# A change to a kernel

A Trainium2 kernel in raw Bass. Each change is traced through the code before it is run; then its result is given, and at the end why.

## The inputs

From the reference program:

~~~python
D_MODEL = 1024
BATCH = 1
SEQ = 256
DEPTH = 1
HEAD_DIM = 64
N_HEADS_MOBA = 8
N_HEADS_FOX = 8
MOBA_WIDTH = N_HEADS_MOBA * HEAD_DIM
FOX_WIDTH = N_HEADS_FOX * HEAD_DIM
MIX_WIDTH = MOBA_WIDTH + FOX_WIDTH
IN_WIDTH = 3 * MOBA_WIDTH + 3 * FOX_WIDTH + N_HEADS_FOX
MOBA_BLOCK = 256
MOBA_TOPK = 3
MOBA_QCHUNK = 64
FOX_QBLOCK = 128
N_BUCKETS = 32
MAX_DISTANCE = 128
N_MEM = 256
XATTN_HEADS = 4
XATTN_HEAD_DIM = D_MODEL // XATTN_HEADS
PEER_HEADS = 8
PEER_NKEYS = 128
PEER_N_EXPERTS = PEER_NKEYS * PEER_NKEYS
PEER_TOPK = 16
PEER_DKEY = 128
PEER_TOKEN_CHUNK = 128
EPS = 1e-6
NEG_INF = -1e30
kernel_name = "hymba_moba_fox_peer_layer"
_drawn_inputs = setup_inputs
def setup_inputs(seed: int = 0) -> dict:
    key = jax.random.key(seed)
    ks = jax.random.split(key, 24)
    nrm = lambda k, shape, s: jax.random.normal(k, shape, jnp.float32) * s
    gain = lambda k, shape: 1.0 + 0.01 * jax.random.normal(k, shape, jnp.float32)
    L = DEPTH
    return {
        "x": nrm(ks[0], (BATCH, SEQ, D_MODEL), 1.0),
        "mem": nrm(ks[1], (BATCH, N_MEM, D_MODEL), 1.0),
        "norm_mix": gain(ks[2], (L, D_MODEL)),
        "w_in": nrm(ks[3], (L, D_MODEL, IN_WIDTH), D_MODEL ** -0.5),
        "b_forget": 2.0 + 0.1 * jax.random.normal(ks[4], (L, N_HEADS_FOX), jnp.float32),
        "rel_bias": nrm(ks[5], (N_BUCKETS, N_HEADS_MOBA), 0.5),
        "g_moba_out": gain(ks[6], (L, MOBA_WIDTH)),
        "g_fox_out": gain(ks[7], (L, FOX_WIDTH)),
        "w_out": nrm(ks[8], (L, MIX_WIDTH, D_MODEL), MIX_WIDTH ** -0.5),
        "norm_xattn": gain(ks[9], (L, D_MODEL)),
        "norm_mem": gain(ks[10], (L, D_MODEL)),
        "w_xq": nrm(ks[11], (L, D_MODEL, D_MODEL), D_MODEL ** -0.5),
        "w_xk": nrm(ks[12], (L, D_MODEL, D_MODEL), D_MODEL ** -0.5),
        "w_xv": nrm(ks[13], (L, D_MODEL, D_MODEL), D_MODEL ** -0.5),
        "w_xo": nrm(ks[14], (L, D_MODEL, D_MODEL), D_MODEL ** -0.5),
        "norm_ffn": gain(ks[15], (L, D_MODEL)),
        "w_peer_query": nrm(ks[16], (L, D_MODEL, PEER_HEADS * PEER_DKEY), D_MODEL ** -0.5),
        "peer_subkeys_1": nrm(ks[17], (L, PEER_HEADS, PEER_NKEYS, PEER_DKEY // 2), (PEER_DKEY // 2) ** -0.5),
        "peer_subkeys_2": nrm(ks[18], (L, PEER_HEADS, PEER_NKEYS, PEER_DKEY // 2), (PEER_DKEY // 2) ** -0.5),
        "peer_expert_down": nrm(ks[19], (L, PEER_N_EXPERTS, D_MODEL), D_MODEL ** -0.5),
        "peer_expert_up": nrm(ks[20], (L, PEER_N_EXPERTS, D_MODEL), PEER_HEADS ** -0.5),
        "norm_final": gain(ks[21], (D_MODEL,)),
    }
def setup_inputs(seed=0):
    import zlib
    import numpy as np
    out = dict(_drawn_inputs(seed))
    spreads = {}
    factors = {'norm_mix': 3.129,
     'g_moba_out': 5.164,
     'g_fox_out': 5.415,
     'norm_xattn': 8.0,
     'norm_mem': 8.0,
     'norm_ffn': 35.944,
     'norm_final': 30.019}
    for name, (base, spread) in spreads.items():
        noise = np.random.default_rng([zlib.crc32(name.encode()), seed]).standard_normal(out[name].shape)
        drawn = base * np.exp(spread * noise) if base else spread * noise
        out[name] = __import__('jax').numpy.asarray(drawn.astype(out[name].dtype))
    for name, factor in factors.items():
        out[name] = (out[name] * factor).astype(out[name].dtype)
    return out
~~~

## The kernel

This version passes the check below. Parts that the changes do not touch are left out, as marked.

~~~python
import math
from contextlib import ExitStack
import numpy as np
import concourse.bass as bass
from concourse import mybir
P = 128
D = 1024
SEQ = 256
T = SEQ // P
M = 256
KC = D // P
HD = 64
NH = 8
BLK = 512
XH_N, XHD = 4, 256
PH, PK = 8, 16
NKEY = 128
N_BUCKETS, MAX_DISTANCE = 32, 128
EPS = 1e-6
NEG = -1e30
W_SLOTS = 6
MEM_SLOT = 5
HC = BLK // 2
NS = 6
NB = 2
RINGS = ((0, 6), (48, 8), (80, 10), (100, 12))
RING = RINGS[-1][1]
SIDE_END = 148
LAG = 4
SPT = PH * PK
FDIST = 384
# ... lines 32 to 45 left out
def hybrid_layer(nc, A, out, bias_scratch):
    f32, i32, u32, f32r = mybir.dt.float32, mybir.dt.int32, mybir.dt.uint32, mybir.dt.float32r
    ALU, ACT, AX = mybir.AluOpType, mybir.ActivationFunctionType, mybir.AxisListType
# ... lines 49 to 52 left out
    SLOT = dict(zip(blocks, (0, 1, 2, 3, 4, 0, 1, 2, 3, 4, 0, 1, 2, 3, 4, MEM_SLOT)))
    NTH = {key: [k for k in blocks if SLOT[k] == SLOT[key]].index(key) + 1 for key in blocks}
    BEFORE = {key: [k for k in blocks if SLOT[k] == SLOT[key]][NTH[key] - 2] for key in blocks if NTH[key] > 1}
    halves = [(name, b, i) for name, b in blocks if name in ("w_xk", "w_xv", "w_in") for i in range(2)]
    HN = {key: q for q, key in enumerate(halves)}
    def half_job(q):
        name, b, i = halves[q]
        return {"w_xk": ("mK", b, i), "w_xv": ("mV", b, i), "w_in": ("winv" if i == 0 else "wina", b, i)}[name]
    def HN_of(st):
        return HN[({"mK": "w_xk", "mV": "w_xv"}[st[0]], st[1], st[2])]
    def quarters(name, t, i):
        return [(name, t, i, part) for part in range(4)]
    def high(q):
        return [("high", q, 0)] if q < len(halves) else []
    def low(q):
        return [("low", q, 0)] if q < len(halves) else []
    def head(t, h):
        return ([("PT", t, h)], [("S", t, h + 2)] if h + 2 < 2 * NH else [], [("O", t, h - 1)] if h else [])
    def whole_head(t, h):
        return sum(head(t, h), [])
    W_HALVES = 12
# ... lines 74 to 100 left out
    last = quarters(*half_job(len(halves) - 1))
# ... lines 102 to 131 left out
    HURRIED = (("wq", 0, 0), ("sc", 0, 0), ("sc", 0, 1))
    OWN = ("root_x", "rstd_x", "xnorm", "square_p", "root_p", "rstd_p")
    def after_slot(n, products):
        own = []
        for i, (at, st) in enumerate(slots):
            if products and isinstance(at, tuple):
                own += [(i, st + (part,)) for part, when in enumerate(at) if when == n]
            elif products:
                own += [(i, st + (None,))] if at == n else []
            else:
                last = at[-1] if isinstance(at, tuple) else at
                own += [(i, st)] if (last if st[0] in OWN else last + (1 if st in HURRIED else LAG)) == n else []
        own.sort(key=lambda e: (e[1][0] in ("xPT",), e[0]))
        return [st for _, st in own]
    def buffer(n):
        since, size = [r for r in RINGS if r[0] <= n][-1]
        return (n - since) % size
    def users(n):
        return [m for m in range(n) if buffer(m) == buffer(n)]
    FREED_BY = {2: ("wout", 1, 1), 4: ("wout", 1, 0), 6: ("xq", 1, 1), 8: ("xO", 1, XH_N - 1), 10: ("xo", 1, 1)}
    def block_heads(t, b):
        return range(1 if t == 0 and b == 0 else 4 * b, 4 * b + 4)
    TOP = ("keys", "key places", "keys out", "more keys", "more key places", "candidates", "sums", "sum places",
           "sums out", "more sums", "more sum places", "pairs", "ones", "picks", "experts", "gates")
    CHOICE = ("pairs", "ones", "picks", "experts")
    FIRST_TOP = TOP[:8] + tuple("first " + part for part in CHOICE) + TOP[8:11] + tuple(
# ... lines 158 to 168 left out
    def whole(steps, part):
        return [st[:3] for st in steps if len(st) == 3 or st[3] in (None, part)]
# ... lines 171 to 178 left out
    MN = {key: n for n, key in enumerate(m_jobs)}
    VN = {key: n for n, key in enumerate(v_jobs)}
    AN = {key: n for n, key in enumerate(a_jobs)}
    ctx = ExitStack()
    with ctx:
        def sb(name, shape, dt=f32):
            return ctx.enter_context(nc.sbuf_tensor(name, shape, dt))
        def pb(name, shape, dt=f32):
            return ctx.enter_context(nc.psum_tensor(name, shape, dt))
        def sem(name):
            return ctx.enter_context(nc.semaphore(name))
        first = ExitStack()
        with first:
            W_r, SPARE_r, QKVB_r, XH_r, SG_r, diag_r = [
                first.enter_context(nc.sbuf_tensor(name + "_r", shape, f32r))
                for name, shape in (("weights", [P, W_SLOTS, KC * BLK]), ("spare", [P, 4, D]), ("qkvb", [P, 8, D]),
                                    ("x_and_h", [P, T, 2, D]), ("scaled_gffn", [P, 2, D]), ("diag", [P, NS, P]))]
        W = sb("weights", [P, W_SLOTS, KC * BLK])
        SPARE = sb("spare", [P, 4, D])
        QKVB = sb("qkvb", [P, 8, D])
        XH = sb("x_and_h", [P, T, 2, D])
        SG = sb("scaled_gffn", [P, 2, D])
        diag = sb("diag", [P, NS, P])
        Q = QKVB[:, 0:2, :].rearrange("p t (c x) -> p t c x", c=KC)
        K = QKVB[:, 2:4, :].rearrange("p t (c x) -> p t c x", c=KC)
        V = QKVB[:, 4:6, :]
        B = QKVB[:, 6:8, :].rearrange("p a (h x) -> p (a h) x", h=4)
        X = [XH[:, t, 0, :] for t in range(T)]
        HTpage = [XH[:, t, 1, :] for t in range(T)]
        HT = [h.rearrange("p (c x) -> p c x", c=KC) for h in HTpage]
        KM = sb("mem_k", [P, KC, M])
        VM = sb("mem_v", [P, 2, D])
        XS = SG[:, 0, :]
        XQ = XS[:, :].rearrange("p (c x) -> p c x", c=KC)
        gffn = SG[:, 1, :]
        ident = sb("ident", [P, P])
        FM = sb("fox_mask", [P, SEQ])
        Ssb = sb("s_sb", [P, 2, SEQ])
        both = sb("probs_and_t", [P, 4, SEQ])
        Pr, PT = both[:, 0:2, :], both[:, 2:4, :]
        XPr = sb("x_probs", [P, 2, M])
        XPT = sb("x_probs_t", [P, 2, M])
# ... lines 221 to 228 left out
        stat = sb("stat", [P, 16])
        eps = sb("eps", [P, 1])
# ... lines 231 to 252 left out
        IDX = sb("expert_idx", [P, 3, PK], i32)
        GATE = sb("gates", [P, 3, PK])
# ... lines 255 to 261 left out
        ROWS = [QKVB[:, 2 * i:2 * i + 2, :].rearrange("p a x -> p (a x)") for i in range(NB)]
# ... lines 263 to 266 left out
        def wslot(name, b):
            return SLOT[(name, b)]
        def wblk(name, b):
            return W[:, wslot(name, b), :].rearrange("p (k c) -> p k c", k=KC)
        SALL = [XH[:, 0, :, :].rearrange("p a x -> p (a x)"), W[:, wslot("w_xq", 1), 0:2 * D]]
        QR = [XS[:, :].rearrange("p (h x) -> p h x", h=PH),
              W[:, wslot("w_xq", 0), 0:D].rearrange("p (h x) -> p h x", h=PH)]
        gfin = W[:, wslot("w_xo", 0), 0:D]
        sk_nat = gffn[:, :].rearrange("p (h x) -> p h x", h=PH)
        brow = Pr[0:NH, :, :].rearrange("p a x -> p (a x)")[:, 0:FDIST]
        onehot = Ssb[0:N_BUCKETS + 1, :, :].rearrange("p a x -> p (a x)")[:, 0:FDIST]
        YS = X
# ... lines 279 to 285 left out
        def half_block(q, of):
            wname, b, half = halves[q]
            return of[:, wslot(wname, b), :].rearrange("p (k c) -> p k c", k=KC)[:, :, half * HC:(half + 1) * HC]
        v_pair, a_pair = pb("v_bank", [P, D]), pb("a_bank", [P, D])
        vb = [v_pair[:, i * BLK:(i + 1) * BLK] for i in range(2)]
        ab = [a_pair[:, i * BLK:(i + 1) * BLK] for i in range(2)]
        y = pb("y", [P, D])
        hp = pb("h_psum", [P, D])
        mb = [hp[:, i * BLK:(i + 1) * BLK] for i in range(2)]
        YP = [y, v_pair]
        HP = [hp, a_pair]
        v_full, v_free = sem("v_full"), sem("v_free")
        a_full, a_free = sem("a_full"), sem("a_free")
        m_full, m_free, m_added = sem("m_full"), sem("m_free"), sem("m_added")
        ld_x = [sem(f"ld_x{t}") for t in range(T)]
        ld_query = [sem(f"ld_query{b}") for b in range(2)]
        ld_mem = [sem(f"ld_mem{m}") for m in range(2)]
        ld_gain, ld_sk, ld_rel, ld_wf, ld_gffn, ld_gfin = (sem("ld_gain"), sem("ld_sk"), sem("ld_rel"),
                                                           sem("ld_wf"), sem("ld_gffn"), sem("ld_gfin"))
        w_first, first_high, first_low = sem("w_first"), sem("first_high"), sem("first_low")
        w_full = [sem(f"w_full{i}") for i in range(W_SLOTS)]
        id_ready, fm_ready, rel_one, io_ready = sem("id_ready"), sem("fm_ready"), sem("rel_one"), sem("io_ready")
        pool_ch, eps_ready = sem("pool_ch"), sem("eps_ready")
        sum_done = sem("sum_done")
        sq_done = sem("sq_done")
        xs_done = sem("xs_done")
        brow_out, ld_bias = sem("brow_out"), sem("ld_bias")
        fz, fe, fe1, fl, nc_ready = sem("fz"), sem("fe"), sem("fe1"), sem("fl"), sem("nc_ready")
        high_ready, low_ready = sem("high_ready"), sem("low_ready")
        mh_ready, ml_ready, hh_ready, hl_ready = sem("mh_ready"), sem("ml_ready"), sem("hh_ready"), sem("hl_ready")
        p_ready, o_full = sem("p_ready"), sem("o_full")
        o_raw = sem("o_raw")
        xmax, xp = sem("xmax"), sem("xp")
        top_in, top_exp, idx_ready, gate_ready = sem("top_in"), sem("top_e"), sem("idx_ready"), sem("gate_ready")
        row_in = [sem(f"row_in{i}") for i in range(RING)]
        dot_done, gelu_done, diag_done, up_used = (sem("dot_done"), sem("gelu_done"), sem("diag_done"),
                                                   sem("up_used"))
        dve_ch = sem("dve_ch")
        w_done, hp_ready, top_ch = sem("w_done"), sem("hp_ready"), sem("top_ch")
        out_ready, out_done = sem("out_ready"), sem("out_done")
        def bank_of(key):
            if key in MN:
                return mb[MN[key] % 2]
            return vb[VN[key] % 2] if key in VN else ab[AN[key] % 2]
        def full(key):
            if key in MN:
                return m_full, MN[key] + 1
            return (v_full, VN[key] + 1) if key in VN else (a_full, AN[key] + 1)
        def freed(key):
            if key in MN:
                by_vector = key[0] == "wout"
                return (m_added if by_vector else m_free,
                        len([k for k in m_jobs[:MN[key] + 1] if (k[0] == "wout") == by_vector]))
            return (v_free, VN[key] + 1) if key in VN else (a_free, AN[key] + 1)
        roots = [st for st in ordered if st[0] in ("root_m", "root_h", "o_root", "root_x", "root_p")]
        roots += [("root_y", 0, 0), ("root_y", 1, 0)]
        BY_STEPS = [st for st in roots if st[1] == 1 and st[0] in ("root_x", "root_p")] + [("root_y", 0, 0)]
        SUMS = {key: n + 1 for n, key in enumerate(roots)}
        SQ = {key: n + 1 for n, key in enumerate(st for st in roots if st not in BY_STEPS)}
        scales = [st for st in whole(main, 3) + [st for _, st in slots]
                  if st[0] in ("scale_m", "scale_h", "o_scale")]
        XN = {key: n + 1 for n, key in enumerate(scales)}
        SN = {key[1:]: n for n, key in enumerate(st for st in main if st[0] == "S")}
        def col(name, t, i):
            return {"root_m": i, "root_h": 2 + t, "o_root": 4 + 2 * t + i, "root_x": 8 + 2 * t,
                    "root_p": 9 + 2 * t, "root_y": 12 + t}[name]
        ROWS += [W[:, wslot("w_xq", b), 2 * D:4 * D] for b in range(2)]
        ROWS += [KM[:, :, :].rearrange("p c x -> p (c x)"), VM[:, :, :].rearrange("p a x -> p (a x)")]
        ROWS += [W[:, wslot("w_xo", 1), 2 * D * i:2 * D * (i + 1)] for i in range(2)]
        def rms(name, t):
            return stat[:, col(name, t, 0):col(name, t, 0) + 1]
        MEM = [MEMS[:, 0, m, :] for m in range(2)]
        MEMT = [MEMS[:, 1, m, :].rearrange("p (c x) -> p c x", c=KC) for m in range(2)]
        block = ctx.enter_context(nc.Block())
        def load_gain(engine, r):
            name, lo, n = (("norm_mix", 0, 8), ("g_moba_out", 8, 4), ("g_fox_out", 12, 4), ("norm_xattn", 16, 8),
                           ("norm_mem", 24, 8), ("norm_ffn", 32, 8))[r]
            engine.dma_start(grow[lo:lo + n, :], A[name][0].rearrange("(k p) -> k p", p=P)).then_inc(ld_gain, 16)
        @block.sync
        def _(sp):
            def used_up(name, b):
                if name == "w_out":
                    return full(("wout", 1, b))
                return full(({"w_xk": "mK", "w_xv": "mV", "w_in": "wina"}[name], b, 1))
            def load_block(name, b):
                key = (name, b)
                if key in BEFORE:
                    sp.wait_ge(*used_up(*BEFORE[key]))
                src = A[name][0].rearrange("(k p) c -> p k c", p=P)[:, :, b * BLK:(b + 1) * BLK]
                sp.dma_start(W[:, SLOT[key], :].rearrange("p (k c) -> p k c", k=KC), src)\
                    .then_inc(w_full[SLOT[key]], 16)
            for t in range(T):
                sp.dma_start(X[t], A["x"][0, t * P:(t + 1) * P, :]).then_inc(ld_x[t], 16)
            load_gain(sp, 1)
            load_gain(sp, 2)
            for half, landed in enumerate((w_first, w_full[SLOT[("w_in", 0)]])):
                own = slice(half * HC, (half + 1) * HC)
                sp.dma_start(wblk("w_in", 0)[:, :, own], A["w_in"][0].rearrange("(k p) c -> p k c", p=P)[:, :, own])\
                    .then_inc(landed, 16)
            sp.wait_ge(rel_one, 1)
            sp.dma_start(relb[0:N_BUCKETS, :], A["rel_bias"]).then_inc(ld_rel, 16)
            sp.dma_start(onehot, A["bucket_rows"]).then_inc(ld_rel, 16)
            sp.dma_start(bf[:, :], A["b_forget"][0].rearrange("(h a) -> h a", a=1)).then_inc(ld_wf, 16)
            sp.dma_start(wf[:, :, :], A["w_in"][0].rearrange("(k p) c -> p k c", p=P)[:, :, 6 * BLK:6 * BLK + NH])\
                .then_inc(ld_wf, 16)
            load_block("w_in", 1)
            for m in range(2):
                sp.dma_start(MEM[m], A["mem"][0, m * P:(m + 1) * P, :]).then_inc(ld_mem[m], 16)
            for b in range(2, 5):
                load_block("w_in", b)
            load_block("w_in", 5)
            load_block("w_xk", 0)
            sp.wait_ge(brow_out, 16)
            for h in range(NH):
                toeplitz = bass.AP(tensor=bias_scratch.tensor, offset=h * P * FDIST + P - 1,
                                   ap=[[FDIST - 1, P], [1, SEQ]])
                sp.dma_start(B[:, h, :], toeplitz).then_inc(ld_bias, 16)
            for name, b in (("w_xk", 1), ("w_xv", 0), ("w_xv", 1)):
                load_block(name, b)
            sp.wait_ge(*full(("wina", 5, 1)))
            sp.wait_ge(*full(("winv", 5, 0)))
            for half, name in enumerate(("peer_subkeys_1", "peer_subkeys_2")):
                sp.dma_start(sk_nat[:, :, half * HD:(half + 1) * HD], A[name][0].rearrange("h n d -> n h d"))\
                    .then_inc(ld_sk, 16)
            load_block("w_out", 0)
            load_block("w_out", 1)
            sp.wait_ge(*full(("skT", 0, 1)))
            sp.dma_start(gffn[:, :], A["norm_ffn"][0:1, :].broadcast_to([P, D])).then_inc(ld_gffn, 16)
            load_block("w_xq", 0)
            load_block("w_xq", 1)
            sp.wait_ge(*full(("mV", 1, 1)))
            load_block("w_xo", 0)
            load_block("w_xo", 1)
            for b in range(2):
                if b == 1:
                    sp.wait_ge(o_full, 2 * T)
                sp.dma_start(w_query[b], A["w_peer_query"][0].rearrange("(k p) c -> p k c", p=P)
                             [:, :, b * BLK:(b + 1) * BLK]).then_inc(ld_query[b], 16)
            sp.wait_ge(v_full, VN[("xo", 1, 0)] + 1)
            sp.dma_start(gfin, A["norm_final"].rearrange("(a d) -> a d", a=1).broadcast_to([P, D]))\
                .then_inc(ld_gfin, 16)
            for t in range(T):
                sp.wait_ge(out_ready, t + 1)
                sp.dma_start(out[0, t * P:(t + 1) * P, :], YS[t]).then_inc(out_done, 16)
            sp.wait_ge(out_done, 16 * T)
        @block.gpsimd
        def _(pool):
            def link(ins, n):
                ins.then_inc(pool_ch, 1)
                pool.wait_ge(pool_ch, n)
            link(pool.memset(ident[:], 0.0), 1)
            pool.affine_select(out=ident[:], in_=ident[:], compare_op=ALU.not_equal, fill=1.0, base=0,
                               pattern=[[-1, P]], channel_multiplier=1).then_inc(id_ready, 1)
            pool.memset(relb[:], 1.0).then_inc(rel_one, 1)
            pool.memset(eps[:], EPS).then_inc(eps_ready, 1)
            link(pool.memset(FM[:], 0.0), 2)
            pool.affine_select(out=FM[:], in_=FM[:], compare_op=ALU.is_ge, fill=NEG, base=P,
                               pattern=[[-1, SEQ]], channel_multiplier=1).then_inc(fm_ready, 1)
            pool.iota(iota16[:], [[1, PK]], base=0, channel_multiplier=0,
                      allow_small_or_imprecise_dtypes=True).then_inc(io_ready, 1)
            for n in range(T * SPT):
                H, k = n // PK, n % PK
                if n == 0:
                    pool.wait_ge(idx_ready, 1)
                elif n == 8 or n > 8 and k == 0:
                    pool.wait_ge(idx_ready, H + 2)
                if users(n):
                    pool.wait_ge(up_used, users(n)[-1] + 1)
                elif buffer(n) in FREED_BY:
                    pool.wait_ge(*full(FREED_BY[buffer(n)]))
                pool.indirect_dma_start(ROWS[buffer(n)], None, expert_rows,
                                        bass.IndirectOffsetOnAxis(ap=IDX[:, H % 3, k:k + 1], axis=0))\
                    .then_inc(row_in[buffer(n)], 16)
        @block.scalar
        def _(act):
            for r in (4, 0, 3, 5):
                load_gain(act, r)
            act.wait_ge(eps_ready, 1)
            nc.scalar.activation(stat[:, 15:16], eps[:, 0:1], ACT.Sqrt)
            norm_n = [0]
            def square(key, src, junk):
                norm_n[0] += 1
                n = col(*key)
                nc.scalar.activation(junk, src, ACT.Square, scale=D ** -0.5 if key in BY_STEPS else 1.0,
                                     accum_out=stat[:, n:n + 1]).then_inc(sum_done, 1)
            def root(key, src, junk, width):
                square(key, src, junk)
                root_of_sum(key, width)
            def root_of_sum(key, width):
                n = col(*key)
                if key in BY_STEPS:
                    return
                act.wait_ge(sum_done, norm_n[0])
                nc.scalar.activation(stat[:, n:n + 1], stat[:, n:n + 1], ACT.Sqrt, bias=eps[:, 0:1],
                                     scale=1.0 / width).then_inc(sq_done, 1)
            def job(key):
                act.wait_ge(*full(key))
                return bank_of(key)
            def step(name, t, i):
# ... lines 485 to 487 left out
                if name == "root_m":
                    act.wait_ge(ld_mem[i], 16)
                    root(key, MEM[i], hp[:, :], D)
                elif name == "root_h":
                    act.wait_ge(ld_x[t], 16)
                    root(key, X[t], V[:, t, :], D)
                elif name == "bias":
                    src = job(key)
                    act.copy(brow, src[0:NH, 0:FDIST]).then_inc(a_free, 1)
# ... lines 497 to 544 left out
                elif name == "S":
# ... lines 546 to 550 left out
                    nc.scalar.activation(Pr[:, n % 2, 0:nk], Ssb[:, n % 2, 0:nk], ACT.Exp,
                                         bias=nmx[:, n % 2:n % 2 + 1], scale=-1.0,
                                         accum_out=rsum[:, t, i:i + 1]).then_inc(p_ready, 1)
                elif name == "PT":
                    src, n, nk = job(key), SN[(t, i)], (t + 1) * P
# ... lines 556 to 567 left out
                elif name == "xS":
                    n = t * XH_N + i
                    src = job(key)
                    act.wait_ge(xmax, n + 1)
                    nc.scalar.activation(XPr[:, n % 2, :], src[:, 0:M], ACT.Exp, bias=xnmx[:, n % 2:n % 2 + 1],
                                         scale=rms("root_x", t),
                                         accum_out=xsum[:, n % 2:n % 2 + 1]).then_inc(a_free, 1)
                elif name == "xPT":
                    src = job(key)
# ... lines 577 to 600 left out
            def top_softmax(H):
                act.wait_ge(top_in, H + 1)
                nc.scalar.activation(texp[:], tv[:], ACT.Exp, bias=tneg[:, 0:1], scale=rms("root_p", H // PH),
                                     accum_out=tsum[:, 0:1])\
                    .then_inc(top_exp, 1)
            def weight(n):
                i, H, k = n % NS, n // PK, n % PK
                act.wait_ge(dot_done, n + 1)
                nc.scalar.activation(gel[:, i:i + 1], dots[:, i:i + 1], ACT.Gelu, scale=rms("root_p", n // SPT)).then_inc(gelu_done, 1)
                act.wait_ge(gelu_done, n + 1)
                if k == 0:
                    act.wait_ge(gate_ready, H + 1)
                nc.scalar.activation(wgt[:, i:i + 1], gel[:, i:i + 1], ACT.Copy, scale=GATE[:, H % 3, k:k + 1])\
                    .then_inc(w_done, 1)
                act.wait_ge(w_done, n + 1)
                if n >= NS:
                    act.wait_ge(up_used, n - NS + 1)
                nc.scalar.activation(diag[:, i, :], ident[:, :], ACT.Copy, scale=wgt[:, i:i + 1])\
                    .then_inc(diag_done, 1)
            for st in whole(main, 3):
                step(*st)
            for n in range(T * SPT):
                weight(n)
                if n < SIDE_END:
                    for st in after_slot(n, False):
                        step(*st)
                for part, H in top_at.get(n, []):
                    if part == "more sum places":
                        top_softmax(H)
                if n == SPT + NB:
                    act.wait_ge(up_used, SPT)
                    root(("root_y", 0, 0), YP[0][:, :], HTpage[0], D)
            nc.scalar.activation(stat[:, 15:16], eps[:, 0:1], ACT.Sqrt)
            act.wait_ge(up_used, T * SPT)
            root(("root_y", 1, 0), YP[1][:, :], HTpage[1], D)
        @block.vector
        def _(dve):
            chain = [0]
            def link(ins):
                ins.then_inc(dve_ch, 1)
                chain[0] += 1
                dve.wait_ge(dve_ch, chain[0])
            def job(key):
                dve.wait_ge(*full(key))
                return bank_of(key)
            def rstd(key):
                c = col(*key)
                if key in BY_STEPS:
                    return rsqrt_by_steps(key, stat[:, c:c + 1])
                dve.wait_ge(sq_done, SQ[key])
                link(nc.vector.reciprocal(stat[:, c:c + 1], stat[:, c:c + 1]))
                return stat[:, c:c + 1]
            def rsqrt_by_steps(key, m):
                dve.wait_ge(sum_done, SUMS[key])
                link(nc.vector.tensor_scalar(m, m, EPS, None, ALU.add))
                link(nc.vector.tensor_scalar(guess_u[:, :], m.bitcast(u32), 1, None, ALU.logical_shift_right))
                link(nc.vector.tensor_copy(guess[:, :], guess_u[:, :]))
                link(nc.vector.tensor_scalar(guess_i[:, :], guess[:, :], -1.0, float(0x5f3759df), ALU.mult, ALU.add))
                r = guess_i[:, :].bitcast(f32)
                for i in range(4):
                    link(nc.vector.scalar_tensor_tensor(out=corr[:, :], in0=r, scalar=r, in1=m,
                                                        op0=ALU.mult, op1=ALU.mult))
                    link(nc.vector.tensor_scalar(corr[:, :], corr[:, :], -0.5, 1.5, ALU.mult, ALU.add))
                    to = m if i == 3 else guess[:, :]
                    link(nc.vector.tensor_tensor(to, r, corr[:, :], ALU.mult))
                    r = guess[:, :]
                return m
            def gained(key, half, dst, c0):
                src = job(key)
                gain = gcol[:, c0 + 4 * half:c0 + 4 * half + 4].unsqueeze(2).broadcast_to([P, 4, P])
                nc.vector.tensor_tensor(dst[:, 4 * half:4 * half + 4, :],
                                        src[:, :].rearrange("p (c x) -> p c x", c=4),
                                        gain, ALU.mult).then_inc(freed(key)[0], 1)
            def step(name, t, i):
                key = (name, t, i)
# ... lines 676 to 686 left out
                elif name == "scale_m":
                    r = rstd(("root_m", 0, i))
                    nc.vector.tensor_scalar(MEM[i], MEM[i], r, None, ALU.mult).then_inc(xs_done, 1)
                elif name == "scale_h":
                    r = rstd(("root_h", t, 0))
                    nc.vector.tensor_scalar(V[:, t, :], X[t], r, None, ALU.mult).then_inc(xs_done, 1)
                elif name == "memT":
                    gained(key, i, MEMT[t], 24)
# ... lines 695 to 731 left out
                elif name == "fsum":
                    dve.wait_ge(fe, 1)
                    nc.vector.tensor_scalar(small[:, 2, :], small[:, 2, :], 1.0, None, ALU.add).then_inc(fe1, 1)
                    dve.wait_ge(fl, 1)
                    link(nc.vector.tensor_tensor(small[:, 0, :], small[:, 2, :], small[:, 1, :], ALU.subtract))
# ... lines 737 to 754 left out
                elif name == "S":
# ... lines 756 to 763 left out
                    nc.vector.tensor_tensor_reduce(out=Ssb[:, n % 2, 0:nk], in0=src[:, 0:nk], in1=add,
                                                   scale=-1.0, scalar=3e38, op0=ALU.add, op1=ALU.min,
                                                   accum_out=nmx[:, n % 2:n % 2 + 1]).then_inc(v_free, 1)
                elif name == "o_out":
                    own = slice(i * NH, (i + 1) * NH)
# ... lines 769 to 771 left out
                    nc.vector.tensor_tensor(
                        HTpage[t][:, i * BLK:(i + 1) * BLK].rearrange("p (h x) -> p h x", h=NH),
                        y[:, i * BLK:(i + 1) * BLK].rearrange("p (h x) -> p h x", h=NH),
                        rinv[:, t, own].unsqueeze(2).broadcast_to([P, NH, HD]),
                        ALU.mult).then_inc(o_raw, 1)
                elif name == "o_scale":
                    r = rstd(("o_root", t, i))
                    part = HTpage[t][:, i * BLK:(i + 1) * BLK]
                    nc.vector.tensor_scalar(part, part, r, None, ALU.mult).then_inc(xs_done, 1)
                elif name == "oT":
                    gained(key, i, HT[t], 8)
# ... lines 783 to 792 left out
                elif name == "xS":
                    n = t * XH_N + i
                    src, m = job(key), xnmx[:, n % 2:n % 2 + 1]
                    link(nc.vector.tensor_reduce(m, src[:, 0:M], AX.X, ALU.max, negate=True))
                    nc.vector.tensor_scalar(m, m, rms("root_x", t), None, ALU.mult).then_inc(xmax, 1)
                elif name == "xnorm":
                    n = t * XH_N + i
                    dve.wait_ge(a_free, AN[("xS", t, i)] + 1)
                    link(nc.vector.reciprocal(xinv[:, n % 2:n % 2 + 1], xsum[:, n % 2:n % 2 + 1]))
                    nc.vector.tensor_scalar(XPr[:, n % 2, :], XPr[:, n % 2, :], xinv[:, n % 2:n % 2 + 1], None,
                                            ALU.mult).then_inc(xp, 1)
                elif name == "xO":
                    src = job(key)
# ... lines 806 to 809 left out
                elif name == "start":
                    dve.wait_ge(*freed(("xq", 0, 1)))
                    dve.wait_ge(ld_gffn, 16)
                    nc.vector.tensor_tensor(HP[0][:, :], X[0], gffn[:, :], ALU.mult).then_inc(hp_ready, 1)
            top_n = [0]
            def t_mark(ins):
                ins.then_inc(top_ch, 1)
                top_n[0] += 1
                return top_n[0]
            def after(k):
                dve.wait_ge(top_ch, k)
            top_mark = {}
            def top_part(part, H):
# ... lines 823 to 858 left out
                elif part in ("sum places", "more sum places"):
# ... lines 860 to 862 left out
                    if lo:
                        nc.vector.tensor_scalar(tneg[:, 0:1], tv[:, 0:1], -1.0, rms("root_p", H // PH),
                                                ALU.mult, ALU.mult).then_inc(top_in, 1)
                elif part == "sums out":
                    after(top_mark["sum places"])
                    top_mark[part] = t_mark(nc.vector.match_replace(cand[:, :], tv[:, 0:8], cand[:, :], -3e38))
                elif part == "pairs":
                    after(top_mark["sum places"])
                    t_mark(nc.vector.tensor_scalar(pab[:, 0, ks], pos[:, ks], 4, None, ALU.logical_shift_right))
                    after(t_mark(nc.vector.tensor_scalar(pab[:, 1, ks], pos[:, ks], 15, None, ALU.bitwise_and)))
                    top_mark[part] = t_mark(nc.vector.tensor_copy(pabf[:, :, ks], pab[:, :, ks]))
                elif part == "ones":
# ... lines 875 to 879 left out
                elif part == "picks":
                    after(top_mark["ones"])
                    for s in range(2):
                        top_mark[part] = t_mark(nc.vector.tensor_tensor(
                            hot[:, s, ks, :], hot[:, s, ks, :],
                            kf[:, s, :].unsqueeze(1).broadcast_to([P, nk, PK]), ALU.mult))
                elif part == "experts":
                    after(top_mark["picks"])
                    after(t_mark(nc.vector.tensor_reduce(picked[:, :, ks], hot[:, :, ks, :], AX.X, ALU.add)))
                    nc.vector.scalar_tensor_tensor(out=IDX[:, H3, ks], in0=picked[:, 0, ks], scalar=float(NKEY),
                                                   in1=picked[:, 1, ks], op0=ALU.mult, op1=ALU.add)\
                        .then_inc(idx_ready, 1)
                elif part == "gates":
                    dve.wait_ge(top_exp, H + 1)
                    after(t_mark(nc.vector.reciprocal(tinv[:, :], tsum[:, :])))
                    nc.vector.tensor_scalar(GATE[:, H3, :], texp[:, :], tinv[:, 0:1], None, ALU.mult)\
                        .then_inc(gate_ready, 1)
                    dve.sem_clear(top_ch)
            def static_scores(H):
                return SALL[H // PH][:, (H % PH) * 2 * NKEY:(H % PH + 1) * 2 * NKEY]
            def dot(n):
                i, rows = n % NS, ROWS[buffer(n)][:, 0:D]
                dve.wait_ge(row_in[buffer(n)], 16 * (len(users(n)) + 1))
                if n >= NS:
                    dve.wait_ge(gelu_done, n - NS + 1)
                nc.vector.tensor_tensor_reduce(out=rows, in0=HP[n // SPT][:, :], in1=rows,
                                               scale=1.0, scalar=0.0, op0=ALU.mult, op1=ALU.add,
                                               accum_out=dots[:, i:i + 1]).then_inc(dot_done, 1)
            def start_second():
                dve.wait_ge(a_free, len(a_jobs))
                nc.vector.tensor_tensor(HP[1][:, :], X[1], gffn[:, :], ALU.mult).then_inc(hp_ready, 1)
            def finish(t, rows):
                r = rstd(("root_y", t, 0))
                dve.wait_ge(ld_gfin, 16)
                nc.vector.scalar_tensor_tensor(out=YS[t], in0=rows, scalar=r, in1=gfin,
                                               op0=ALU.mult, op1=ALU.mult).then_inc(out_ready, 1)
            for st in whole(main, 3):
                step(*st)
            scores_from = {1: ("sc", 0, 1), 4: ("sc", 0, 3), PH: ("sc", 1, 1), PH + 4: ("sc", 1, 3)}
            for n in range(T * SPT):
                if n == SPT:
                    start_second()
                if n % SPT == 0:
                    dve.wait_ge(hp_ready, n // SPT + 1)
                dot(n)
                if n < SIDE_END:
                    for st in after_slot(n, False):
                        step(*st)
                for part, H in top_at.get(n, []):
                    if part == "keys" and H in scores_from:
                        dve.wait_ge(*freed(scores_from[H]))
                    top_part(part, H)
                if n == SPT + NS:
                    finish(0, YP[0][:, :])
            finish(1, YP[1][:, :])
        assert buffer(SIDE_END) == 0 and RING % NS == 0
        @block.tensor
        def _(pe):
            def bank_for(key):
                before = MN if key in MN else VN if key in VN else AN
                jobs = m_jobs if key in MN else v_jobs if key in VN else a_jobs
                if before[key] >= 2:
                    pe.wait_ge(*freed(jobs[before[key] - 2]))
                return bank_of(key)
            def weights(name, b):
                pe.wait_ge(w_full[SLOT[(name, b)]], 16 * NTH[(name, b)])
                return wblk(name, b)
            def transposes(key, rows, half):
                bank = bank_for(key)
                for c in range(4):
                    k = 4 * half + c
                    ins = nc.tensor.transpose(bank[:, c * P:(c + 1) * P], rows[:, k * P:(k + 1) * P], ident[:, :])
                ins.then_inc(full(key)[0], 1)
            def product(bank, lo, n, lhs, rhs, chunks=KC, some=None):
                for k in some or range(chunks):
                    ins = nc.tensor.matmul(bank[:, lo:lo + n], lhs(k), rhs(k), start=(k == 0), stop=(k == chunks - 1))
                return ins
            def split_product(bank, lo, n, a_high, a_low, b_high, b_low, some=range(KC), first=False):
                for k in some:
                    if first and k % 4 == 0:
                        pe.wait_ge(first_low, k // 4 + 1)
                        pe.wait_ge(hl_ready, T * (k // 4 + 1))
                    for p, (a, b) in enumerate(((a_high, b_high), (a_high, b_low), (a_low, b_high))):
                        ins = nc.tensor.matmul(bank[:, lo:lo + n], a(k), b(k),
                                               start=(k == 0 and p == 0), stop=(k == KC - 1 and p == 2))
                return ins
            def h_high(k):
                return HH_r[:, :, k * P:(k + 1) * P]
            def h_low(k):
                return HL_r[:, :, k * P:(k + 1) * P]
            def mem_high(k):
                return MH_r[:, :, k * P:(k + 1) * P]
            def mem_low(k):
                return ML_r[:, :, k * P:(k + 1) * P]
            def half_product(bank, q, high, low, rows, part=None):
                w_low, w_high = half_block(q, W_r), WH_r[q % 2]
                if q and part in (None, 0):
                    pe.wait_ge(low_ready, q)
                some = range(KC) if part is None else range(4 * (part % 2), 4 * (part % 2) + 4)
                for c in range(2) if part is None else [part // 2]:
                    if rows:
                        ins = split_product(bank, c * HC, HC, lambda k: high(k)[:, c, :], lambda k: low(k)[:, c, :],
# ... lines 982 to 986 left out
            def quarter(part):
                return range(4) if part is None else range(part, part + 1)
            def step(name, t, i, part=None):
                key = (name, t, i)
                begins, ends = part in (None, 0), part in (None, 3)
                if name == "gains":
                    pe.wait_ge(id_ready, 1)
# ... lines 994 to 1112 left out
                elif name == "xo":
# ... lines 1114 to 1118 left out
                    for c in quarter(part):
                        ins = product(bank, 0, BLK, lambda k: XQ[:, k, :], lambda k: w[:, k, :],
                                      some=range(2 * c, 2 * c + 2))
                    if ends:
# ... lines 1123 to 1130 left out
                elif name in ("wq", "wq_first"):
                    w, bank = w_query[i], bank_of(key)
                    if begins:
                        pe.wait_ge(ld_query[i], 16)
                        pe.wait_ge(*freed(("pT", t, 0 if name == "wq_first" else 1)))
                        if key == late_query[0]:
                            pe.wait_ge(dot_done, SPT)
                        bank_for(key)
                    if name == "wq_first":
                        product(bank, 0, P, lambda k: w[:, k, 0:P], lambda k: HT[t][:, k, :], some=range(4))
                        pe.wait_ge(*freed(("pT", t, 1)))
                        ins = product(bank, 0, P, lambda k: w[:, k, 0:P], lambda k: HT[t][:, k, :], some=range(4, KC))
                    for c in quarter(part) if name == "wq" else []:
                        if 4 * i + c in block_heads(t, i):
                            ins = product(bank, c * P, P, lambda k: w[:, k, c * P:(c + 1) * P],
                                          lambda k: HT[t][:, k, :])
                    if ends:
                        ins.then_inc(full(key)[0], 1)
                elif name in ("sc", "sc_first"):
                    quad, lo = i // 2, (i % 2) * HD
                    pe.wait_ge(*freed(("wq" if name == "sc" else "wq_first", t, quad)))
                    bank = bank_for(key)
                    for h in block_heads(t, quad) if name == "sc" else range(1):
                        hh = h - 4 * quad
                        ins = nc.tensor.matmul(bank[:, hh * NKEY:(hh + 1) * NKEY], QR[t][lo:lo + HD, h, :],
                                               skT[lo:lo + HD, h, :], start=True, stop=True)
                    ins.then_inc(full(key)[0], 1)
            def y_start(t, b):
                nc.tensor.matmul(YP[t][:, b * BLK:(b + 1) * BLK], ident[:, :], X[t][:, b * BLK:(b + 1) * BLK],
                                 start=True, stop=False)
            def up(n, i, r, t, last):
                pe.wait_ge(diag_done, n + 1)
                for b in range(2):
                    ins = nc.tensor.matmul(YP[t][:, b * BLK:(b + 1) * BLK], diag[:, i, :],
                                           ROWS[r][:, D + b * BLK:D + (b + 1) * BLK], start=False, stop=last)
                ins.then_inc(up_used, 1)
            def flat_up(n):
                up(n, n % NS, buffer(n), n // SPT, n % SPT == SPT - 1)
            def warm(products):
                for _ in range(products):
                    nc.tensor.matmul(y[:, 0:P], ident[:, :], ident[:, :], start=True, stop=True)
            pe.wait_ge(id_ready, 1)
            warm(8)
            for st in main:
                step(*st)
                if st == ("hT", 0, 0):
                    warm(2)
                if st == ("hT", 1, 1):
                    warm(6)
            for n in range(SPT):
                flat_up(n)
                for st in after_slot(n, True):
                    step(*st)
            pe.wait_ge(v_free, len(v_jobs))
            for b in range(2):
                y_start(1, b)
            for n in range(SPT, SIDE_END):
                flat_up(n)
                for st in after_slot(n, True):
                    step(*st)
            with pe.Fori(0, (T * SPT - SIDE_END - 1) // RING) as m:
                for r in range(RING):
                    up(m * RING + (SIDE_END + r), (SIDE_END + r) % NS, r, 1, False)
            for n in range(SIDE_END + (T * SPT - SIDE_END - 1) // RING * RING, T * SPT):
                flat_up(n)
INPUTS = ["x", "mem", "norm_mix", "w_in", "b_forget", "rel_bias", "g_moba_out", "g_fox_out", "w_out", "norm_xattn",
          "norm_mem", "w_xq", "w_xk", "w_xv", "w_xo", "norm_ffn", "w_peer_query", "peer_subkeys_1",
          "peer_subkeys_2", "peer_expert_down", "peer_expert_up", "norm_final"]
def kernel(**inputs):
# ... lines 1200 to 1208 left out
    for key, a in arrays.items():
        aps[key[3:]] = nc.dram_tensor(key, a.shape, mybir.dt.from_np(a.dtype), kind="ExternalInput").ap()
    out = nc.dram_tensor("out", (1, SEQ, D), mybir.dt.float32, kind="ExternalOutput").ap()
    bias_scratch = nc.dram_tensor("bias_scratch", (NH, P, FDIST), mybir.dt.float32).ap()
# ... lines 1213 to 1216 left out
~~~

## The check

Each version is built for the chip and then run in the instruction-level simulator with its race detector on. The run must end, and the outputs must be finite and agree with the reference within bounds. A version can fail by a data race, a semaphore race, a deadlock, NaN or inf, wrong values, a read of memory that it has not written, or a refusal by the build. The simulator fills memory that was never written with NaN and refuses most reads of bytes that still belong to an earlier tile.

## Change 1, to the kernel above

~~~diff
--- before.py
+++ after.py
@@ -323,6 +323,9 @@
         dve_ch = sem("dve_ch")
         w_done, hp_ready, top_ch = sem("w_done"), sem("hp_ready"), sem("top_ch")
         out_ready, out_done = sem("out_ready"), sem("out_done")
+        y_half, last_sums, last_part, gained_rows = (sem("y_half"), sem("last_sums"), sem("last_part"),
+                                                     sem("gained_rows"))
+        last_rstd, last_scaled = sem("last_rstd"), sem("last_scaled")
         def bank_of(key):
             if key in MN:
                 return mb[MN[key] % 2]
@@ -424,10 +427,11 @@
             sp.wait_ge(v_full, VN[("xo", 1, 0)] + 1)
             sp.dma_start(gfin, A["norm_final"].rearrange("(a d) -> a d", a=1).broadcast_to([P, D]))\
                 .then_inc(ld_gfin, 16)
-            for t in range(T):
-                sp.wait_ge(out_ready, t + 1)
-                sp.dma_start(out[0, t * P:(t + 1) * P, :], YS[t]).then_inc(out_done, 16)
-            sp.wait_ge(out_done, 16 * T)
+            sp.wait_ge(out_ready, 1)
+            sp.dma_start(out[0, 0:P, :], YS[0]).then_inc(out_done, 16)
+            sp.wait_ge(out_ready, 2)
+            sp.dma_start(out[0, P:2 * P, 0:BLK], YS[1][:, 0:BLK]).then_inc(out_done, 16)
+            sp.wait_ge(out_done, 16 * 3)
         @block.gpsimd
         def _(pool):
             def link(ins, n):
@@ -631,8 +635,27 @@
                     act.wait_ge(up_used, SPT)
                     root(("root_y", 0, 0), YP[0][:, :], HTpage[0], D)
             nc.scalar.activation(stat[:, 15:16], eps[:, 0:1], ACT.Sqrt)
-            act.wait_ge(up_used, T * SPT)
-            root(("root_y", 1, 0), YP[1][:, :], HTpage[1], D)
+            parts, r = stat[:, 0:2], col("root_y", 1, 0)
+            for b in range(2):
+                if b == 0:
+                    act.wait_ge(y_half, 1)
+                else:
+                    act.wait_ge(up_used, T * SPT)
+                nc.scalar.activation(HTpage[1][:, b * BLK:(b + 1) * BLK], YP[1][:, b * BLK:(b + 1) * BLK], ACT.Square,
+                                     accum_out=parts[:, b:b + 1]).then_inc(last_sums, 1)
+                act.wait_ge(last_sums, b + 1)
+                if b == 0:
+                    nc.scalar.activation(parts[:, 0:1], parts[:, 0:1], ACT.Identity, bias=eps[:, 0:1],
+                                         scale=1.0 / D).then_inc(last_part, 1)
+            act.wait_ge(last_part, 1)
+            nc.scalar.activation(stat[:, r:r + 1], parts[:, 1:2], ACT.Sqrt, bias=parts[:, 0:1],
+                                 scale=1.0 / D).then_inc(sq_done, 1)
+            act.wait_ge(last_rstd, 1)
+            act.wait_ge(gained_rows, 2)
+            nc.scalar.activation(YS[1][:, BLK:D], YS[1][:, BLK:D], ACT.Copy, scale=stat[:, r:r + 1])\
+                .then_inc(last_scaled, 1)
+            act.wait_ge(last_scaled, 1)
+            act.dma_start(out[0, P:2 * P, BLK:D], YS[1][:, BLK:D]).then_inc(out_done, 16)
         @block.vector
         def _(dve):
             chain = [0]
@@ -931,7 +954,20 @@
                     top_part(part, H)
                 if n == SPT + NS:
                     finish(0, YP[0][:, :])
-            finish(1, YP[1][:, :])
+            for b in range(2):
+                if b == 0:
+                    dve.wait_ge(y_half, 1)
+                else:
+                    dve.wait_ge(up_used, T * SPT)
+                nc.vector.tensor_tensor(YS[1][:, b * BLK:(b + 1) * BLK], YP[1][:, b * BLK:(b + 1) * BLK],
+                                        gfin[:, b * BLK:(b + 1) * BLK], ALU.mult).then_inc(gained_rows, 1)
+            r = col("root_y", 1, 0)
+            dve.wait_ge(sq_done, SQ[("root_y", 1, 0)])
+            nc.vector.reciprocal(stat[:, r:r + 1], stat[:, r:r + 1]).then_inc(last_rstd, 1)
+            dve.wait_ge(last_rstd, 1)
+            dve.wait_ge(gained_rows, 1)
+            nc.vector.tensor_scalar(YS[1][:, 0:BLK], YS[1][:, 0:BLK], stat[:, r:r + 1], None, ALU.mult)\
+                .then_inc(out_ready, 1)
         assert buffer(SIDE_END) == 0 and RING % NS == 0
         @block.tensor
         def _(pe):
@@ -1163,6 +1199,8 @@
                 for b in range(2):
                     ins = nc.tensor.matmul(YP[t][:, b * BLK:(b + 1) * BLK], diag[:, i, :],
                                            ROWS[r][:, D + b * BLK:D + (b + 1) * BLK], start=False, stop=last)
+                    if t == 1 and last and b == 0:
+                        ins.then_inc(y_half, 1)
                 ins.then_inc(up_used, 1)
             def flat_up(n):
                 up(n, n % NS, buffer(n), n // SPT, n % SPT == SPT - 1)
~~~

### Trace

1. Hunks in order.
   - Semaphores: six added: `y_half`, `last_sums`, `last_part`, `gained_rows`, `last_rstd`, `last_scaled`.
   - Sync: the output loop becomes a store of `YS[0]`, then a store of columns 0:512 of `YS[1]`, then a wait for `16 * 3`.
   - Scalar: the last root is taken in two halves over `YP[1]`, with partial sums in `stat[:, 0:2]`. The engine also scales columns 512:1024 of `YS[1]` and stores them.
   - Vector: `finish(1, ...)` becomes two gain products, a reciprocal, and a scale of columns 0:512.
   - Tensor: the last `up` of t=1 increments `y_half` on its b=0 matmul.

2. Does `y_half` rise exactly once? The condition is `t == 1 and last and b == 0`.
   - `flat_up(127)` has last True but t = 127 // 128 = 0, so there is no increment.
   - `flat_up(128)` to `flat_up(147)` have last False. Calls inside `Fori` pass `1, False`.
   - With SIDE_END 148 and RING 12, (256 - 148 - 1) // 12 = 8 trips cover 148..243. The flat tail covers 244..255.
   - n=255 gives t=1 and 255 % 128 = 127, so last is True and b=0 increments once.
   - `up_used` stays on the b=1 matmul, so each instruction carries one increment and the count still reaches 256.

3. What is complete when `y_half` is 1? The increment sits on the matmul itself. The Trainium skill's PSUM page says an engine-attached increment fires on completion, and that matmuls complete in program order. All 128 contributions to columns 0:512 of `v_pair` are then in. The b=1 matmul may still be writing columns 512:1024. `[P, D]` in fp32 is 4096 bytes, two 2 KiB banks, so that write goes to the other bank. The b=1 reads on both engines wait for `up_used` 256. The tensor write does not overlap them.

4. Do the two readers collide? Scalar's Square and Vector's `tensor_tensor` both start on `y_half` 1 and both read bank 0 of `v_pair`. Later both start on `up_used` 256 and read bank 1. No semaphore separates them. The removed version did separate them: `finish` waited through `rstd` for the Scalar root. The skill's PSUM page says two engines on one bank and quadrant collide even when both only read. On the chip this is a real hazard. As an ordering question it is read against read: neither touches the other's destination (`HTpage[1]` against `X[1]`), so no value depends on the order. The printed lines do not show whether the simulator's detector reports two reads of one bank. This stays open as the main risk.

5. Partial sums. `parts` is `stat[:, 0:2]`, the columns of `root_m` for i=0 and 1. Is an old reader still live? `scale_m` reads them and raises `xs_done`, long before the tail; Vector then issues 256 dots, and Scalar has waited for `dot_done` 256 in `weight`. VectorE is strict FIFO, so those reads precede. `col` gives no other key columns 0 or 1.

6. Scalar chain.
   - b=0: Square accumulates into column 0, `last_sums` goes to 1, and the engine waits for 1. Identity writes s0/1024 + eps in place and raises `last_part` to 1.
   - b=1: Square accumulates into column 1, `last_sums` goes to 2, and the engine waits for 2. It then waits for `last_part` 1.
   - Sqrt(s1/1024 + parts[0]) goes to column r. `root_y` with t=1 gives 12 + 1 = 13. This equals sqrt(mean + eps), with eps added once.
   - Every same-engine read of a fresh value is behind a wait. The [P,1] bias and scale operands are forms the engine takes.

7. Does `sq_done` still match `SQ`? `("root_y", 1, 0)` is not in `BY_STEPS` and is last in `roots`, so its number is the last one. The removed `root` gave one `sq_done` increment and the new Sqrt gives one. The lost `sum_done` increment was the last. Its only waiters outside Scalar are the `BY_STEPS` keys, and `root_y` t=0 comes earlier, so no waiter is left short.

8. Vector tail.
   - Each half of `YS[1]` is y times `gfin`. `ld_gfin` was waited for by Vector in `finish(0)` at n=134, so `gfin` is present.
   - `YS[1]` is `X[1]`. Its last readers on Tensor and Vector are `y_start(1, b)`, which completed on the Tensor queue before `y_half`, and `start_second`, whose `hp_ready` Vector waited for at n=128.
   - Reciprocal rewrites column 13 after `sq_done`. The scale waits for `last_rstd` 1 and `gained_rows` 1. The first of the two FIFO increments is the b=0 product.
   - Each product has one PSUM tensor input and one SBUF input, which is legal.

9. Second half and stores.
   - Scalar waits for `last_rstd` 1 and `gained_rows` 2, so both products are complete before it scales 512:1024. Vector's scale covers 0:512, so the writes are disjoint; both only read column 13.
   - The Scalar DMA follows `last_scaled` 1. The Sync DMA follows `out_ready` 2, where the first increment is `finish(0)`.
   - `out_done` receives three increments of 16, and its only wait is 48, the total. No intermediate value is used.
   - The output regions are rows 0:128, rows 128:256 columns 0:512, and columns 512:1024. They cover everything once.

10. Can the tail deadlock? Tensor waits for nothing new. Vector's products need only Tensor. Scalar's Sqrt needs only Tensor. Reciprocal needs Sqrt; Scalar's scale needs reciprocal and the products. No cycle exists. Is `HTpage[1]` still read when the b=0 Square writes it as junk? Its last printed reader `wq` belongs to side work issued on Tensor before n=148, hence complete at `y_half`. The printed `ROWS` entries do not use that page; part of the list is left out. Roughly 81 semaphores in the printed lines become 87, against the 256 on the core, of which some are reserved.

11. Weighing. Counts, values, ordering of writes and stores all close. The riskiest new access is the paired read of `YP[1]` from step 4. Its tensor writes are closed by `act.wait_ge(y_half, 1)`, `dve.wait_ge(y_half, 1)` and the `up_used` waits, but nothing separates the two readers from each other. If the check counts read-read bank sharing, the failure is a data race. As memory accesses no write is unordered, so a pass is the likelier forecast, with the bank conflict as the chief alternative.

Verdict before the run: it passes the check (chance of passing: 69 in 100).

### Result

The version failed with a data race.

~~~text
PsumBankConflict: PSUM bank conflict (core 0): Activation READ(v_bank) and the earlier DVE READ(v_bank) both use PSUM bank 0, partitions 0-31, and nothing orders them: the earlier instruction is DVE instruction #1241 and engine Activation is only synchronized with DVE instructions through #1240.
Prior Instruction I-5516 : DVE TensorTensor wait:S[y_half]>=1 out=[dt.float32@x_and_h_set+2048:[[4096, 128], [1, 512]]] in=[dt.float32@v_bank_set:[[1024, 128], [1, 512]], dt.float32@weights_set+16384:[[24576, 128], [1, 512]]] op=AluOpType.mult  update:S[gained_rows]++1
Current Instruction I-3410 : ACT Activation wait:S[y_half]>=1 out=[dt.float32@x_and_h_set+3072:[[4096, 128], [1, 512]], dt.float32@stat_set:[[16, 128], [1, 1]]] in=[dt.float32@v_bank_set:[[1024, 128], [1, 512]], 0, 1, 0] func=ActivationFunctionType.Square  update:S[last_sums]++1
~~~

## Trying a fix

Step 4 found this: both streams start on `y_half`, so ACT I-3410 and DVE I-5516 read `v_bank` bank 0 unordered; the `up_used` pair repeats it in bank 1. Each gain product must wait for its half's Square. Squares go first because the root needs their sums.

~~~diff
--- before.py
+++ after.py
@@ -960,4 +960,5 @@
                 else:
                     dve.wait_ge(up_used, T * SPT)
+                dve.wait_ge(last_sums, b + 1)
                 nc.vector.tensor_tensor(YS[1][:, b * BLK:(b + 1) * BLK], YP[1][:, b * BLK:(b + 1) * BLK],
                                         gfin[:, b * BLK:(b + 1) * BLK], ALU.mult).then_inc(gained_rows, 1)
~~~

`last_sums` reaches 1 and 2 when the Squares of banks 0 and 1 complete, so each Vector read of a bank follows Scalar's. Vector on bank 0 may still run beside Scalar on bank 1, which is a different bank. Neither Square waits for Vector's tail, so no cycle appears. The `last_sums` increments are ordered by Scalar's own waits. A fault hidden behind the first, perhaps around `stat` or `gained_rows`, is the remaining risk. Chance of passing: 88 in 100.

The patched version passed the check.

The pass confirms that, with both products held behind the Squares, the check reports no further fault; the bank 1 wait was not tested alone, and the patched version was not run on a chip. The patch cures the fault. The try's "must" is too strict: the two readers of a bank need only be ordered, and putting the Square first is a choice. The patch gives up only the start of each product beside its own Square; the bank 0 product may still run beside the bank 1 Square. Vector's `y_half` and `up_used` waits are now implied by `last_sums`.

## Why change 1 failed

The rule, in the message and on the Trainium skill's PSUM page, is that two engines may not use one bank and quadrant at once, two reads included. A run on a chip would be harmed if the reads overlap: that page reports `PSUM_COLLISION` and wrong data in the readers. Before the change, `finish` reached its read only through `rstd`, after Scalar's read.

The trace in hindsight. Step 4 found the exact pair and step 11 kept it only as the chief alternative to a pass. Step 4 rightly called the pair a real hazard on the chip, then weighed it by whether a value depends on the order of the reads. The fault lies in their overlap, where colliding readers mostly get wrong data, so harmless order does not clear the pair. Step 4 then left open whether the detector reports two reads, although it had already quoted the rule covering them. Step 11's ground for a pass, that no write is unordered, does not answer a rule that covers two reads.

Step 7 holds: the old `root` gave one `sum_done` increment, which Scalar itself also waited for; removing both is sound. Step 6's order holds: its `last_part` wait comes after the b=1 `last_sums` wait, as stated.

To carry over. When a change lets two different engines among Tensor, Scalar and Vector use one PSUM bank and quadrant, check that something orders the two accesses. This holds for reads and writes alike, two reads included, and also for different columns of the bank.
